# A change to a kernel

A Trainium2 kernel in raw Bass. Each change is traced through the code before it is run; then its result is given, and at the end why.

## The inputs

From the reference program:

~~~python
D_MODEL = 1024
BATCH = 1
SEQ = 512
DEPTH = 2
DA_HEADS = 8
DA_HEAD_DIM = 64
DA_WIDTH = DA_HEADS * 2 * DA_HEAD_DIM
SSD_WIDTH = D_MODEL
SSD_HEAD_DIM = 64
SSD_HEADS = SSD_WIDTH // SSD_HEAD_DIM
SSD_GROUPS = 2
SSD_STATE = 128
SSD_CONV = 4
SSD_CHUNK = 128
SSD_CONV_DIM = SSD_WIDTH + 2 * SSD_GROUPS * SSD_STATE
SW_HEADS = 16
SW_KV_HEADS = 2
SW_GQ = SW_HEADS // SW_KV_HEADS
SW_HEAD_DIM = 64
SW_WIDTH = SW_HEADS * SW_HEAD_DIM
SW_KV_WIDTH = SW_KV_HEADS * SW_HEAD_DIM
WINDOW = 128
Q_BLOCK = 128
EPS = 1e-5
N_EVEN = (DEPTH + 1) // 2
N_ODD = DEPTH // 2
EVEN_IN = 4 * DA_WIDTH + SSD_WIDTH + SSD_CONV_DIM + SSD_HEADS
EVEN_SPLITS = [DA_WIDTH, 2 * DA_WIDTH, 3 * DA_WIDTH, 4 * DA_WIDTH,
               4 * DA_WIDTH + SSD_WIDTH, 4 * DA_WIDTH + SSD_WIDTH + SSD_CONV_DIM]
ODD_IN = 2 * SW_WIDTH + 2 * SW_KV_WIDTH
ODD_SPLITS = [SW_WIDTH, SW_WIDTH + SW_KV_WIDTH, SW_WIDTH + 2 * SW_KV_WIDTH]
DEPTH_2 = 1
HEAD_DIM = 64
SB_HEADS = 4
DSA_HEADS = 4
NSA_HEADS = 4
def setup_inputs(seed=0):
    out = dict(first_inputs(seed))
    for name, value in second_inputs(seed + 1).items():
        if name != "x":
            out[name + "_2"] = value
    return out
def setup_inputs(seed=0):
    import zlib
    import numpy as np
    out = dict(_drawn_inputs(seed))
    spreads = {}
    factors = {'conv_b_a': 2.788,
     'ssd_norm_a': 3.955,
     'lambda_q1_a': 8.0,
     'lambda_k1_a': 8.0,
     'lambda_k2_a': 2.8,
     'subln_a': 6.812,
     'norm_c': 7.126,
     'b_in_c': 4.336,
     'cmp_pos_k_2': 8.0,
     'cmp_pos_v_2': 3.475,
     'norm_mem_q_2': 8.0,
     'norm_mem_kv_2': 6.816,
     'sinks_c': 4.913,
     'norm_ffn_2': 8.0}
    for name, (base, spread) in spreads.items():
        noise = np.random.default_rng([zlib.crc32(name.encode()), seed]).standard_normal(out[name].shape)
        drawn = base * np.exp(spread * noise) if base else spread * noise
        out[name] = __import__('jax').numpy.asarray(drawn.astype(out[name].dtype))
    for name, factor in factors.items():
        out[name] = (out[name] * factor).astype(out[name].dtype)
    return out
~~~

## The kernel

This version passes the check below. Parts that the changes do not touch are left out, as marked.

~~~python
import math
from contextlib import ExitStack
import concourse.bass as bass
import numpy as np
from concourse import mybir
F32 = mybir.dt.float32
F32R = mybir.dt.float32r
ALU = mybir.AluOpType
ACT = mybir.ActivationFunctionType
AXX = mybir.AxisListType.X
P = 128
D = 1024
S = 512
NT = S // P
# ... lines 15 to 25 left out
EPS_A = 1e-5
EPS_B = 1e-6
LAMBDA_INIT = 0.8 - 0.6 * math.exp(-0.3 * 0)
RAW = 3
CUT = 2
# ... lines 31 to 53 left out
STAGES = [("in_a", 33), ("in_a2", 12), ("in_a3", 8), ("out_a", 16), ("in_c", 10), ("in_c2", 8), ("out_c", 8), ("in_m", 17),
          ("in_m2", 10), ("in_m3", 14), ("cmp", 4), ("mem_kv", 4), ("up", 6),
          ("out_m", 8), ("mem_q", 1), ("mem_q2", 1), ("mem_out", 2), ("ffn_in", 2 * NFF), ("ffn_out", NFF)]
START = {}
_at = 0
for _n, _c in STAGES:
    START[_n] = _at
    _at += _c
N_UNITS = _at
def build(nc, w_dram, x_dram, mem_dram, const_dram, cols_dram, rows_dram, big_dram, out_dram):
    ctx = ExitStack()
    with ctx:
# ... lines 66 to 78 left out
        LINE = 512
        junk = sb("junk", [P, P])
        cut_hi = at("cut_hi", [P, CUT, UNIT], F32R, take(CUT * UNIT, LINE))
        cut_lo = at("cut_lo", [P, CUT, UNIT], F32R, take(CUT * UNIT, LINE))
# ... lines 83 to 90 left out
        big_row = sb("big_row", [P, D], LINE)
# ... lines 92 to 95 left out
        small = sb("small", [P, 936])
# ... lines 97 to 125 left out
        ident = const("ident")
        ss = small[:, 0:64]
        ms = small[:, 64:128]
        rs = small[:, 128:192]
        neg_half = small[:, 192:256]
        subln8 = small[:, 257:258]
        neg_lam = small[:, 290:291]
        neg_a = small[:, 258:274]
        neg_sink = small[:, 274:290]
        raw_loaded = [lasting_sem(f"raw_loaded{i}") for i in range(RAW)]
        hi_ready, lo_ready = lasting_sem("hi_ready"), lasting_sem("lo_ready")
        weights_used = lasting_sem("weights_used")
        stored = lasting_sem("stored")
        issued = [0]
        cut_before = [0]
        def stream(sp, n_cut):
            end = min(cut_before[0] + n_cut + RAW, N_UNITS)
            for u in range(issued[0], end):
                if u >= RAW:
                    sp.wait_ge(lo_ready, u - RAW + 1)
# ... lines 146 to 154 stand in the diff
            eng.wait_ge(hi_ready, u + 1)
            eng.tensor_tensor(cut_lo[:, u % CUT, :], raw[:, u % RAW, :], cut_hi[:, u % CUT, :].bitcast(F32),
                              ALU.subtract).then_inc(lo_ready, 1)
        def unit(pe, u):
            pe.wait_ge(lo_ready, u + 1)
            return cut_hi[:, u % CUT, :], cut_lo[:, u % CUT, :]
        def product(pe, out, left, right, start, stop):
            a = pe.matmul(out, left[0], right[0], start=start, stop=False)
            pe.matmul(out, left[0], right[1], start=False, stop=False)
            return a, pe.matmul(out, left[1], right[0], start=False, stop=stop)
        def run(*parts):
            n_cut = sum(p.cuts for p in parts)
            with nc.Block() as block:
                @block.sync
                def _(sp):
                    for s in old_sems:
                        sp.sem_clear(s)
                    for p in parts:
                        p.sync(sp)
                    stream(sp, n_cut)
                    for p in parts:
                        p.store(sp)
                @block.tensor
                def _(pe):
                    for p in parts:
                        for _ in p.pe(pe) or ():
                            pass
                @block.scalar
                def _(act):
                    for p in parts:
                        for _ in p.act(act) or ():
                            pass
                @block.vector
                def _(dve):
                    for p in parts:
                        for _ in p.dve(dve) or ():
                            pass
                @block.gpsimd
                def _(pool):
                    for p in parts:
                        p.pool(pool)
            end_stage(n_cut)
        def end_stage(n_cut):
            cut_before[0] += n_cut
            first_unit[0] = cut_before[0] - 1
# ... lines 200 to 202 left out
        class Part:
            cuts = 0
            def sync(self, sp):
                pass
            def store(self, sp):
# ... lines 208 to 218 left out
        const_loaded, x_loaded, small_loaded, big_loaded = (
            sem("const_loaded"), lasting_sem("x_loaded"), sem("small_loaded"), lasting_sem("big_loaded"))
# ... lines 221 to 224 left out
        class Setup(Part):
            def sync(self, sp):
                for t in range(NT):
                    sp.dma_start(x[:, t, :], x_dram[t * P:(t + 1) * P, :]).then_inc(x_tile[t], 16)
            def act(self, act):
                act.dma_start(consts[:, 0:P], const_dram[:, 0:P]).then_inc(const_loaded, 16)
                act.dma_start(cols[:, :], cols_dram).then_inc(small_loaded, 16)
                act.dma_start(rows[:, :], rows_dram.partition_broadcast(P)).then_inc(small_loaded, 16)
# ... lines 233 to 238 left out
        class Lambda(Part):
            def act(self, act):
                act.wait_ge(lam_dots, 2)
                act.activation(small[:, 334:336], small[:, 332:334], ACT.Exp).then_inc(lam_exps, 1)
                act.activation(small[:, 336:352], row("a_log"), ACT.Exp).then_inc(lam_exps, 1)
                act.wait_ge(tables_loaded, 16)
            def dve(self, dve):
# ... lines 246 to 249 left out
                dve.tensor_reduce(small[:, 332:333], scr[:, 0:64], AXX, ALU.add).then_inc(lam_dots, 1)
                dve.tensor_reduce(small[:, 333:334], scr[:, 64:128], AXX, ALU.add).then_inc(lam_dots, 1)
# ... lines 252 to 254 left out
                dve.tensor_scalar(neg_a, small[:, 336:352], -1.0, None, ALU.mult).then_inc(sub_ready, 1)
                dve.tensor_tensor(small[:, 352:353], small[:, 334:335], small[:, 335:336], ALU.subtract)\
                   .then_inc(setup_chain, 1)
                dve.wait_ge(setup_chain, 4)
                dve.tensor_scalar(neg_lam, small[:, 352:353], LAMBDA_INIT, -1.0, ALU.add, ALU.mult)\
# ... lines 260 to 263 left out
        class Norm(Part):
# ... lines 265 to 297 left out
            def beside(self, dve, t, half):
                if t and half == 0:
                    self.add_eps(dve, t - 1)
                elif t:
# ... lines 302 to 334 left out
        class Projection(Part):
            def __init__(self, tag, stage, jobs, outs, nt=NT, banks=(0, 1, 2, 3, 4, 5, 6, 7), norm=None, low="dve", beside=None):
                self.done, self.out_act, self.out_dve = sem(tag + "_done"), sem(tag + "_out_act"), sem(tag + "_out_dve")
                self.u0, self.jobs, self.outs, self.nt, self.banks = START[stage], jobs, outs, nt, banks
# ... lines 339 to 355 left out
            def all_read(self, pe):
                for who, done in (("act", self.out_act), ("dve", self.out_dve)):
                    n = sum(o[0] == who for o in self.outs)
                    if n:
                        pe.wait_ge(done, n)
# ... lines 361 to 367 left out
            def pe(self, pe):
                u, i, n_tok = self.u0, 0, self.nt * P
                for job in self.jobs:
                    if job[0] == "F":
# ... lines 372 to 382 left out
                        z.then_inc(self.done, 1)
# ... lines 384 to 390 left out
                    for k in range(KD):
                        if k % bk == 0:
                            w = unit(pe, u)
                        for t in range(self.nt):
# ... lines 395 to 399 left out
                            if k == KD - 1:
                                z.then_inc(self.done, 1)
# ... lines 402 to 405 left out
            def act(self, act):
                for f in range(self.n + 1):
                    if f < self.n:
                        cut_high(act, self.u0 + f + 1)
                    for i, (who, what, dst, arg) in enumerate(self.outs):
                        if who != "act" or self.last_unit[i] != f - 1:
                            continue
                        act.wait_ge(self.done, i + 1)
# ... lines 414 to 416 left out
                        elif what == "silu":
                            act.activation(dst, bank, ACT.Silu).then_inc(self.out_act, 1)
                        elif what == "tanh":
# ... lines 420 to 423 left out
            def dve(self, dve):
                for f in range(self.n + 1):
                    if self.low == "dve" and f < self.n:
                        cut_low(dve, self.u0 + f + 1)
                    for i, (who, what, dst, arg) in enumerate(self.outs):
                        if who != "dve" or self.last_unit[i] != f - 1:
                            continue
                        dve.wait_ge(self.done, i + 1)
# ... lines 432 to 434 left out
                        elif what == "bias":
                            dve.tensor_scalar(dst, bank, arg[0], arg[1], ALU.add, ALU.mult)\
                               .then_inc(self.out_dve, 1)
                        elif what == "conv":
# ... lines 439 to 455 left out
        class Combine(Part):
            first_bank = 0
            def __init__(self, tag, stage, y, nk, x_back=0, before=None):
                self.done, self.out_dve = sem(tag + "_done"), sem(tag + "_out_dve")
                self.u0, self.y, self.nk, self.x_back, self.before = START[stage], y, nk, x_back, before
# ... lines 461 to 467 left out
            def pe(self, pe):
                split = self.nk - CUT
# ... lines 470 to 472 left out
                for k, b in order:
# ... lines 474 to 485 left out
                    if k == self.nk - 1:
                        z.then_inc(self.done, 1)
            def dve(self, dve):
# ... lines 489 to 492 left out
                for t in range(NT):
                    for half in range(2):
                        b = 2 * t + half
                        xv = x[:, t, half * 512:(half + 1) * 512]
                        dve.wait_ge(self.done, b + 1)
# ... lines 498 to 563 left out
        def attend(tag, units, maps=1, fill=None, squares=None, lead=None):
# ... lines 565 to 570 left out
            fills = fill.n if fill else 0
            def first_turn(step):
                return min(step, n) * fill.pe_turns // n
            def turns(step):
                return sum(first_turn(step) <= f < first_turn(step + 1) for f in fill.starts) if fill else 0
            def pe_turns(step):
                return first_turn(step + 1) - first_turn(step) if fill else 0
            def out_bank(i):
                return ps[:, o_bank + i % nb_o, 0:units[i]["dv"]]
            def turn_bank(i):
                return t_bank + i % nb_t
            names = ["scored", "maxed", "expd", "mixed", "turned", "pT_out", "valued", "out", "chain",
                     "esink", "squared"]
            scored, maxed, expd, mixed, turned, pT_out, valued, out_done, dve_chain, esunk, squared = (
                sem(tag + "_" + m) for m in names)
            def score(i, m):
                return ps[:, (i % NS) * maps + m, 0:units[i]["w"]]
            def prob(i, m):
                a = ((i % NP) * maps + m) * 512
                return scr[:, a:a + units[i]["w"]]
            def pT(i):
                a = (i % NPT) * 512
                return big_row[:, a:a + 512] if maps == 2 else scr[:, 2048 + a:2560 + a]
            def stat(first, i, m=None):
                a = first + (2 * (i % 4) if maps == 2 else i % 8)
                return small[:, a:a + maps] if m is None else small[:, a + m:a + m + 1]
            NMAX, DEN, RDEN, ESINK, RATIO = 300, 308, 316, 324, 354
# ... lines 598 to 606 stand in the diff
                    elif fill:
                        fill.pool(pool)
                def pe(self, pe):
                    filler = fill.pe(pe) if fill else None
                    if lead:
                        lead.pe(pe, filler)
                    for step in range(n + LAG):
                        if step < n:
                            i, u = step, units[step]
                            if i >= NS:
                                pe.wait_ge(expd if u["mask"] is None else maxed, i - NS + 1)
                            for m in range(maps):
                                last = pe.matmul(score(i, m), u["q"][m], u["k"][m], start=True, stop=True)
                            last.then_inc(scored, 1)
                        for _ in range(pe_turns(step)):
                            next(filler, None)
                        if 2 <= step < n + 2:
                            i, u = step - 2, units[step - 2]
                            pe.wait_ge(mixed if maps == 2 else expd, i + 1)
                            if i >= nb_t:
                                pe.wait_ge(pT_out, i - nb_t + 1)
# ... lines 628 to 643 left out
                def act(self, act):
                    filler = fill.act(act) if fill else None
                    if lead:
                        lead.act(act, filler)
# ... lines 648 to 679 left out
                def dve(self, dve):
                    links = [0]
                    filler = fill.dve(dve) if fill else None
                    beside = lead.dve(dve, filler) if lead else None
                    def beside_turns(step):
                        return (min(step + 1, n) * lead.turns // n - min(step, n) * lead.turns // n) if lead else 0
                    if lead:
# ... lines 687 to 691 left out
                    for step in range(n + LAG + 1):
# ... lines 693 to 722 left out
                        if fill and step == 0:
                            fill.prepare(dve)
# ... lines 725 to 741 left out
        def attend_pairs(tag, units, width, fill=None, lead=None, rest=None):
# ... lines 743 to 748 left out
            fills = fill.n if fill else 0
            def first_turn(step):
                return min(step, fill.span or n) * fill.pe_turns // (fill.span or n)
            def turns(step):
                return sum(first_turn(step) <= f < first_turn(step + 1) for f in fill.starts) if fill else 0
            def pe_turns(step, half):
                k = first_turn(step + 1) - first_turn(step) if fill else 0
                return (k + 1) // 2 if half == 0 else k // 2
            names = ["scored", "maxed", "expd", "turned", "pT_out", "valued", "out", "chain", "esink"]
            scored, maxed, expd, turned, pT_out, valued, out_done, dve_chain, esunk = (
                sem(tag + "_" + m) for m in names)
            def score(i, m):
                return ps[:, (i % NS) * 2 + m, 0:units[i]["w"]]
            def prob(i, m):
                a = ((i % NP) * 2 + m) * width
                return scr[:, a:a + units[i]["w"]]
            def place(m):
                return m * width if joint else 0
            def pT(m):
                return scr[:, 4096 - (2 - m) * width:4096 - (1 - m) * width]
            def stat(first, i, m=None):
                a = first + 2 * (i % 4)
                return small[:, a:a + 2] if m is None else small[:, a + m:a + m + 1]
            NMAX, DEN, RDEN, ESINK = 300, 308, 316, 324
# ... lines 773 to 781 stand in the diff
                    elif fill:
                        fill.pool(pool)
                def pe(self, pe):
                    filler = fill.pe(pe) if fill else None
                    if lead:
                        lead.pe(pe, filler)
                    for step in range(n + LAG):
                        if step < n:
                            i, u = step, units[step]
                            if i >= NS:
                                pe.wait_ge(expd if u["mask"] is None else maxed, i - NS + 1)
                            if "ready" in u:
                                pe.wait_ge(*u["ready"])
                            if "halves" in u:
                                for m in range(2):
                                    for half in u["halves"]:
                                        last = pe.matmul(score(i, m), u["q"][m], half, start=half is u["halves"][0],
                                                         stop=half is u["halves"][-1])
                            else:
                                for m in range(2):
                                    last = pe.matmul(score(i, m), u["q"][m], u["k"][m], start=True, stop=True)
# ... lines 803 to 832 left out
                def act(self, act):
                    filler = fill.act(act) if fill else None
                    if lead:
                        lead.act(act, filler)
# ... lines 837 to 870 left out
                def dve(self, dve):
                    links = [0]
                    filler = fill.dve(dve) if fill else None
                    beside = lead.dve(dve, filler) if lead else None
                    def beside_turns(step):
                        return lead.rounds(step + 1) - lead.rounds(step) if lead else 0
                    if lead:
# ... lines 878 to 882 left out
                    for step in range(n + LAG + 1):
# ... lines 884 to 920 left out
                        if fill and step == 0:
                            fill.prepare(dve)
# ... lines 923 to 937 left out
        dt_T = small[:, 400:912]
# ... lines 939 to 956 left out
        units = []
# ... lines 958 to 965 left out
        first_attention = attend("da", units, maps=2, fill=fill_a, squares=lambda i: ss[:, i % NT * 8 + i // NT:i % NT * 8 + i // NT + 1])
        dta = small[:, 400:464]
        dtv = small[:, 464:528]
        decays = small[:, 528:720]
# ... lines 970 to 974 left out
        class GateFill(Part):
# ... lines 976 to 981 left out
            def act_turn(self, act):
# ... lines 983 to 986 left out
                if j >= 0:
                    act.wait_ge(fill_g.done, j + 1)
# ... lines 989 to 995 left out
        class DtAndScale(Part):
# ... lines 997 to 1002 left out
            def act(self, act):
                nabs = small[:, 784:848]
# ... lines 1005 to 1022 left out
            def dve(self, dve):
                v, nabs, relu = small[:, 720:784], small[:, 784:848], small[:, 848:912]
# ... lines 1025 to 1052 left out
        def times_dt(eng, t, done):
            eng.tensor_tensor(xdt[:, t, :].rearrange("p (h d) -> p h d", h=SSD_H),
                              xs_tok[:, t, :].rearrange("p (h d) -> p h d", h=SSD_H),
                              dtv[:, t * 16:(t + 1) * 16].unsqueeze(2).broadcast_to([P, SSD_H, SSD_P]),
                              ALU.mult).then_inc(done, 1)
# ... lines 1058 to 1060 left out
        run_cols = small[:, 784:848]
# ... lines 1062 to 1159 left out
        class Chunks(Part):
# ... lines 1161 to 1244 left out
            def dve(self, dve):
# ... lines 1246 to 1257 left out
                for i in range(8):
# ... lines 1259 to 1279 left out
                    elif c == 0:
# ... lines 1281 to 1294 left out
        class OutA(Part):
            u0, n = START["out_a"], dict(STAGES)["out_a"]
# ... lines 1297 to 1303 left out
            done, out_dve = sem("out_a_done"), sem("out_a_out_dve")
# ... lines 1305 to 1319 left out
            def columns(self, pe, half, v, order):
                w = None
                for k, t in order:
# ... lines 1323 to 1344 left out
                    if k == 15:
                        z.then_inc(self.done, 1)
# ... lines 1347 to 1374 left out
            def act(self, act):
# ... lines 1376 to 1385 left out
                act.dma_start(big_row[:, :], big_dram[0, :].partition_broadcast(P)).then_inc(big_loaded, 16)
# ... lines 1387 to 1405 left out
            def add(self, dve, half, t):
                dve.wait_ge(self.done, NT * half + t + 1)
# ... lines 1408 to 1451 left out
        norm_c = Norm("norm_c", x, NT, EPS_A, "norm_c", part(12288, [NT, D]), out_a.ready,
                      first=START["in_c"], after=out_a)
# ... lines 1454 to 1468 left out
        class Stacks:
# ... lines 1470 to 1472 left out
            def later_act(self, act, f):
# ... lines 1474 to 1487 left out
                elif 2 <= i < 10:
# ... lines 1489 to 1518 left out
        units = []
# ... lines 1520 to 1534 left out
        run(Setup(), norm_a, first_projection, Lambda(), Emptied(first_projection), first_attention, gates, DtAndScale(), TokenMajor(), Chunks(), out_a, norm_c,
            in_c, KeyCopies(),
            Emptied(in_c, 8), attend_pairs("sw", units, 2 * P, fill=fill_c, rest=stacks))
# ... lines 1538 to 1541 left out
        class RowNorm(Part):
# ... lines 1543 to 1558 left out
            def scale(self, dve, t):
                dve.wait_ge(self.rooted, t + 1)
                dve.scalar_tensor_tensor(x[:, t, :], x[:, t, :], rs[:, 32 + t:33 + t], big_row[:, :],
# ... lines 1562 to 1566 left out
            def beside(self, dve, t, half):
                if t == 0:
                    dve.wait_ge(big_loaded, self.loads)
                elif half == 0:
# ... lines 1571 to 1576 left out
            def store(self, sp):
                if self.storing:
                    for t in range(NT):
                        sp.wait_ge(self.scaled, t + 1)
                        sp.dma_start(out_dram[t * P:(t + 1) * P, :], x[:, t, :]).then_inc(stored, 16)
                    sp.wait_ge(stored, 16 * NT)
        class TwoNorms(Norm):
            def __init__(self, tag, eps_x, eps, gain, xs, after, first):
                super().__init__(tag, x, NT, eps, gain, xs, after.ready, first=first, after=after)
                self.weighted, self.squared_x, self.eps_in, self.both, self.root_x, self.x_out = (
                    sem(tag + m) for m in ("_weighted", "_squared_x", "_eps_in", "_both", "_root_x", "_x_out"))
                self.eps_x = eps_x
            def weigh(self, eng, t):
                eng.wait_ge(*self.ready(t))
                eng.tensor_tensor(self.xs[:, t, :], x[:, t, :], big_row[:, :], ALU.mult).then_inc(self.weighted, 1)
# ... lines 1592 to 1625 left out
            def beside(self, dve, t, half):
                if t == 0 and half == 0:
                    dve.wait_ge(big_loaded, 16)
                elif half == 0:
# ... lines 1630 to 1643 left out
            def later(self, dve, f):
# ... lines 1645 to 1648 left out
                if 0 <= t < NT:
                    dve.wait_ge(self.root_x, 1)
                    dve.scalar_tensor_tensor(x[:, t, :], x[:, t, :], rs[:, 32 + t:33 + t], big_row[:, :],
                                             ALU.mult, ALU.mult).then_inc(self.x_out, 1)
        norm_m = TwoNorms("norm_m", EPS_A, EPS_B, "norm_mix", part(12288, [NT, D]), out_c, START["in_m"])
# ... lines 1654 to 1667 left out
        class Mixer(Part):
            n = cuts = dict(STAGES)["in_m"]
            u0 = START["in_m"]
            done, plain_act, plain_dve = sem("in_m_done"), sem("in_m_plain_act"), sem("in_m_plain_dve")
# ... lines 1672 to 1684 left out
            def emptied(self, eng, i):
# ... lines 1686 to 1688 left out
                elif i < N_FT:
# ... lines 1690 to 1700 left out
            def pe(self, pe):
                for j in range(N_FT):
# ... lines 1703 to 1705 left out
                    for k in range(KD):
                        if j == 0:
                            pe.wait_ge(norm_m.out_lo, k + 1)
# ... lines 1709 to 1712 left out
                    z.then_inc(self.done, 1)
                for t in range(NT):
                    self.emptied(pe, N_FT + t - 6)
                for k in range(KD):
                    if k % 2 == 0:
                        w = unit(pe, self.u0 + N_FT + k // 2)
                    for t in range(NT):
# ... lines 1720 to 1723 left out
                        if k == KD - 1:
                            z.then_inc(self.done, 1)
            def act(self, act):
                act.wait_ge(norm_m.squared, NT)
                for f in range(self.n + 1):
# ... lines 1729 to 1731 left out
                    if 0 <= j < N_ROPE:
                        act.wait_ge(self.done, j + 1)
# ... lines 1734 to 1737 left out
                    elif j < N_FT and j % 2 and j > 0:
                        act.wait_ge(self.done, j + 1)
# ... lines 1740 to 1756 left out
            def dve(self, dve):
                for f in range(self.n + 1):
# ... lines 1759 to 1761 left out
                    if 0 <= j < N_ROPE:
                        dve.wait_ge(self.done, j + 1)
# ... lines 1764 to 1771 left out
                    elif 0 <= j < N_FT and j % 2 == 0:
                        dve.wait_ge(self.done, j + 1)
# ... lines 1774 to 1777 left out
                    norm_m.later(dve, f)
                for t in range(NT):
                    dve.wait_ge(self.done, N_FT + t + 1)
                    dve.tensor_copy(tv[:, t, :], self.bank(N_FT + t)).then_inc(self.plain_dve, 1)
        run(turn_c, out_c, norm_m, Mixer())
        gates_done, widx_done = sem("gates_done"), sem("widx_done")
        sa_names = ["sb_z", "sb_nabs", "sb_exp", "sb_ln", "sb_sp", "sb_sum", "sb_w", "sb_o", "sb_out"]
        sb_z, sb_nabs, sb_exp, sb_ln, sb_sp, sb_sum, sb_w, sb_o, sb_out = (sem(m) for m in sa_names)
# ... lines 1786 to 1792 left out
        fill_m2 = Projection("in_m2", "in_m2", [("F",)] * 10,
# ... lines 1794 to 1806 left out
        class StickBreaking(Part):
            cuts = fill_m2.n
            def pool(self, pool):
                fill_m2.pool(pool)
            def pe(self, pe):
                filler = fill_m2.pe(pe)
# ... lines 1813 to 1815 left out
                def logits(h):
                    qh, kh = (ft[h % 2 * 64:h % 2 * 64 + 64, a + h // 2, :] for a in (11, 13))
                    if h >= 2:
                        pe.wait_ge(sb_out, 4 * (h - 1))
# ... lines 1820 to 1857 left out
            def act(self, act):
                filler = fill_m2.act(act)
# ... lines 1860 to 1896 left out
            def dve(self, dve):
                filler = fill_m2.dve(dve)
# ... lines 1899 to 1906 left out
                        dve.wait_ge(sb_sum_of, 4 * h + b + 1)
                        dve.tensor_copy(spl(spl_hi, h, b, b), nab[:, b, b * P:S]).then_inc(sb_hi, 1)
                    for b in range(NT):
                        dve.wait_ge(sb_hi, 4 * h + b + 1)
                        dve.tensor_tensor(spl(spl_lo, h, b, b), nab[:, b, b * P:S], spl(spl_hi, h, b, b).bitcast(F32),
                                          ALU.subtract).then_inc(sb_sp, 1)
                for mask, name in ((ident_r, "ident"), (strict_r, "strict_neg"), (ge_r, "neg_ge"), (ones_r, "neg_ones")):
                    dve.tensor_copy(mask, const(name)).then_inc(sb_masks, 1)
                for t in range(NT):
                    dve.tensor_scalar(tv[:, t, 448:452], tv[:, t, 448:452], 1.0 / 16, None, ALU.mult)\
                       .then_inc(widx_done, 1)
                for _ in range(3):
                    next(filler)
                softplus(0)
                for h in range(4):
                    next(filler)
                    next(filler)
                    for t in range(NT):
                        dve.wait_ge(sb_o, 4 * h + 4)
                        dve.tensor_copy(o_abc[:, t, h * 64:(h + 1) * 64], sb_out_bank(h, t)).then_inc(sb_out, 1)
                    if h < 3:
# ... lines 1928 to 1934 stand in the diff
        ix_scored, ix_relu, ix_sum, ix_top, ix_sel, gate_m2 = (
            sem(m) for m in ("ix_scored", "ix_relu", "ix_sum", "ix_top", "ix_sel", "gate_m2"))
        fill_m3 = Projection("in_m3", "in_m3", [("F",)] * 14,
                             [("act", "tanh", gm[:, 10 + j, :], 0.5) for j in range(14)], banks=(6, 7), low="pool")
        def selected(t):
            return sel[:, sel_at[t]:sel_at[t] + (t + 1) * P]
        def relu_of(t, h):
            return scr[:, relu_at[t][h]:relu_at[t][h] + (t + 1) * P]
# ... lines 1943 to 1949 stand in the diff
        gelued = at("gelued", [32, 256], F32, H_PLACE + 2048)[:, :]
        cm_zero, cm_diag, cm_blocks, cm_hi, cm_lo, cm_hid, cm_gelu, cm_turned, cm_hidden, cm_two, cm_out = (
            sem(m) for m in ("cm_zero", "cm_diag", "cm_blocks", "cm_hi", "cm_lo", "cm_hid", "cm_gelu", "cm_turned",
                             "cm_hidden", "cm_two", "cm_out"))
        def make_blocks(pool):
            pool.wait_ge(ix_scored, 12)
            pool.memset(blocks, 0.0).then_inc(cm_zero, 1)
            pool.wait_ge(cm_zero, 1)
            src = ft[:, 10, :].rearrange("p (n j) -> p j n", j=16)
            for half in range(2):
                pool.tensor_tensor(blocks[:, half * 16:half * 16 + 16, 0:N_CMP], src[:, :, half:half + N_CMP],
                                   col("pos", half * 16, 16).unsqueeze(2).broadcast_to([P, 16, N_CMP]),
                                   ALU.add).then_inc(cm_blocks, 1)
        mem_x = part(5632, [2, D])
        mem_loaded = sem("mem_loaded")
        class Selection:
            span = 17
            costs = [w + 187 if r < P // 8 else w // 4 for w in (256, 384, 512) for r in range(P // 8 + 1)]
# ... lines 1968 to 1976 stand in the diff
                    if f == 7:
                        make_blocks(pool)
            def pe(self, pe, filler):
                for t in range(1, NT):
                    w = (t + 1) * P
                    for h in range(4):
                        i = 4 * (t - 1) + h
# ... lines 1984 to 1989 stand in the diff
                    next(filler)
# ... lines 1991 to 1996 stand in the diff
                    act.wait_ge(ix_scored, i + 1)
                    if i == 11:
                        act.wait_ge(ix_sum, 4)
                    act.activation(relu_of(t, h), ps[:, i % 6, 0:(t + 1) * P], ACT.Relu).then_inc(ix_relu, 1)
                for t in range(NT):
                    act.activation(tv[:, t, 452:464], tv[:, t, 452:464], ACT.Tanh, scale=0.5).then_inc(gates_done, 1)
                for j in range(10):
                    act.activation(gm[:, j, :], gm[:, j, :], ACT.Tanh, scale=0.5).then_inc(gate_m2, 1)
            def dve(self, dve, filler):
                sums = tops = 0
                next(filler)
                for t in range(1, NT):
                    w = (t + 1) * P
                    acc = const("causal")[:, S - w:S]
                    for h in range(4):
                        dve.wait_ge(ix_relu, 4 * (t - 1) + h + 1)
                        if sums % 4:
                            dve.wait_ge(ix_sum, sums)
                        dve.scalar_tensor_tensor(selected(t), relu_of(t, h), tv[:, t, 448 + h:449 + h], acc,
                                                 ALU.mult, ALU.add).then_inc(ix_sum, 1)
# ... lines 2017 to 2024 left out
                for t in range(1, NT):
                    score = selected(t)
                    for r in range(P // 8):
                        top = small[:, 912 + 8 * (r % 2):920 + 8 * (r % 2)]
# ... lines 2029 to 2037 left out
        units = []
# ... lines 2039 to 2048 left out
        class Compression(Part):
            n = cuts = 4
            pe_turns = 32
            u0 = START["cmp"]
            def pe(self, pe):
                pe.wait_ge(cm_lo, 1)
                for q in range(4):
                    w = unit(pe, self.u0 + q)
                    for l in range(8):
# ... lines 2058 to 2064 left out
                        if q * 8 + l == 31:
                            z.then_inc(cm_hid, 1)
# ... lines 2067 to 2072 left out
                pe.matmul(ps[:, 6, 0:32], col("w2", 0, P), hid_k, start=True, stop=True)
                pe.matmul(ps[:, 7, 0:64], hid_v4, col("w2", P, 64), start=True, stop=True).then_inc(cm_two, 1)
            def act(self, act):
                act.wait_ge(fill_m3.done, fill_m3.n)
# ... lines 2077 to 2083 left out
                act.wait_ge(cm_hid, 1)
# ... lines 2085 to 2087 left out
            def dve(self, dve):
# ... lines 2089 to 2096 left out
                dve.tensor_copy(hid_k, ps[:, 6, P:P + 32]).then_inc(cm_hidden, 1)
# ... lines 2098 to 2100 left out
                dve.tensor_copy(kc_T, ps[:, 6, 0:32]).then_inc(cm_out, 1)
                dve.wait_ge(cm_diag, 1)
                for h in range(4):
                    rows_h = slice(32 * h, 32 * h + 32)
                    dve.tensor_copy(vc_diag[rows_h, h * 64:(h + 1) * 64], ps[rows_h, 7, 0:64]).then_inc(cm_out, 1)
        class GatesThenBlocks(Part):
            n = cuts = fill_m3.n + Compression.n
            u0, blocks, rest = fill_m3.u0, Compression(), 12
            pe_turns, span = KD * (fill_m3.n - 1) + rest + Compression.pe_turns, None
            starts = (*range(0, KD * (fill_m3.n - 1), KD), KD * (fill_m3.n - 1) + 2,
                      KD * fill_m3.n, *range(KD * (fill_m3.n - 1) + rest, KD * (fill_m3.n - 1) + rest + Compression.pe_turns, KD))
            def pe(self, pe):
                yield from fill_m3.pe(pe)
                for _ in range(self.rest):
                    yield
                yield from self.blocks.pe(pe)
            def act(self, act):
                gate_turns = fill_m3.act(act)
                for _ in range(fill_m3.n):
                    next(gate_turns)
                    yield
                for _ in gate_turns:
                    pass
                yield from self.blocks.act(act)
            def dve(self, dve):
                for _ in range(fill_m3.n):
                    yield
                yield from self.blocks.dve(dve)
        for t in range(NT):
            w = (t + 1) * P
            for h in (0, 2):
                units.append(dict(q=[token(ft[r, h // 2, :], t) for r in HALVES], k=[ft[r, 6, 0:w] for r in HALVES],
                                  w=w, mask=selected(t) if t else const("causal")[:, S - w:S], slope=[1.0, 1.0],
                                  v=[[tv[:, b, 256:320]] * 2 for b in range(t + 1)],
# ... lines 2135 to 2141 stand in the diff
            sem(m) for m in cs_names)
        cs_flat, cs_turned_p = scr[:, 0:512], scr[:, 512:1024]
        cs_p = cs_flat.rearrange("p (i n) -> p i n", n=32)
        cs_p4 = cs_flat.rearrange("p (t h n) -> p t h n", t=NT, h=4)
        cs_max, cs_den = small[:, 816:832], small[:, 832:848]
        def per_row(a):
            return a.unsqueeze(2).broadcast_to([P, 16, 32])
        def per_tile(name):
            return const(name).rearrange("p (t n) -> p t n", t=NT).unsqueeze(2).broadcast_to([P, NT, 4, 32])
        norm_kv = Norm("norm_kv", mem_x, 2, EPS_B, "norm_mem_kv", scr[:, 1024:3072].rearrange("p (t d) -> p t d", t=2),
                       lambda t: (mem_loaded, 16))
        mem_kT, mem_v = part(25088, [2, 256]), part(25600, [2, 256])
        fill_kv = Projection(
            "mem_kv", "mem_kv", [("F",)] * 2 + [("T", 256, 4)],
            [("act", "copy", mem_kT[:, 0, :], 1.0), ("dve", "copy", mem_kT[:, 1, :], 1.0),
             ("act", "copy", mem_v[:, 0, :], 1.0), ("dve", "copy", mem_v[:, 1, :], 1.0)], nt=2, banks=(0, 1, 5, 6),
            norm=norm_kv)
        class CompressedKeys(Part):
            cuts = fill_kv.n
            def pe(self, pe):
                filler = fill_kv.pe(pe)
                def fill_unit():
                    for _ in range(KD):
                        next(filler)
                for i in range(16):
                    t, h = i // 4, i % 4
                    hp = (h % 2) * 64
                    at_s = (2 * t + h // 2) * 32
                    last = pe.matmul(ps[:, h % 2, at_s:at_s + 32], ft[hp:hp + 64, 4 + h // 2, t * P:(t + 1) * P],
                                     kc_T[hp:hp + 64, :], start=True, stop=True)
                last.then_inc(cs_scored, 1)
                pe.wait_ge(cs_shifted, 1)
                norm_kv.pe(pe)
                fill_unit()
                pe.wait_ge(cs_prob, 1)
                for t in range(NT):
                    last = pe.transpose(ps[:, 4, t * P:(t + 1) * P], cs_flat[:, t * P:(t + 1) * P], ident)
                last.then_inc(cs_turned, 1)
                fill_unit()
                pe.wait_ge(cs_pT, 1)
                for t in range(NT):
                    last = pe.matmul(ps[:, 2 + t // 2, t % 2 * 256:(t % 2 + 1) * 256],
                                     cs_turned_p[:, t * P:(t + 1) * P], vc_diag, start=True, stop=True)
                    if t % 2:
                        last.then_inc(cs_valued, 1)
                for _ in filler:
                    pass
            def act(self, act):
                norm, filler = norm_kv.act(act), fill_kv.act(act)
                next(norm)
                act.wait_ge(cs_shifted, 1)
                act.activation(cs_flat, cs_flat, ACT.Exp).then_inc(cs_exp, 1)
                next(filler)
                for _ in norm:
                    pass
                act.wait_ge(cs_turned, 1)
                act.activation(cs_turned_p, ps[:, 4, :], ACT.Copy).then_inc(cs_pT, 1)
                for _ in filler:
                    pass
            def pool(self, pool):
                norm_kv.pool(pool)
            def dve(self, dve):
                links = [0]
# ... lines 2205 to 2214 left out
                dve.tensor_tensor(cs_p, cs_p, per_row(cs_max), ALU.subtract).then_inc(cs_shifted, 1)
                norm = norm_kv.dve(dve)
                next(norm)
                dve.wait_ge(cs_exp, 1)
                link(dve.tensor_tensor(cs_p4, cs_p4, per_tile("cmp01"), ALU.mult))
                link(dve.tensor_reduce(cs_den, cs_p, AXX, ALU.add))
                link(dve.tensor_scalar(cs_den, cs_den, 1e-30, None, ALU.max))
                link(dve.reciprocal(cs_den, cs_den))
                gate = tv[:, :, 452:464].rearrange("p t (h g) -> p t h g", g=3)[:, :, :, 0]
                den4 = cs_den.rearrange("p (t h) -> p t h", t=NT)
                link(dve.tensor_tensor(den4, den4, gate, ALU.mult))
                dve.tensor_tensor(cs_p, cs_p, per_row(cs_den), ALU.mult).then_inc(cs_prob, 1)
                for _ in norm:
                    pass
                filler = fill_kv.dve(dve)
                next(filler)
                next(filler)
                for i in range(2):
                    dve.wait_ge(cs_valued, i + 1)
                    dve.tensor_tensor(o_abc[:, 2 * i:2 * i + 2, 512:768], ps[:, 2 + i, :].rearrange("p (t d) -> p t d", t=2),
# ... lines 2235 to 2241 stand in the diff
                      lambda k: (o_parts[0][:, k, :], o_parts[1][:, k, :]), 6)
        up_done, up_gated, up_added, up_last, merged_hi, merged_lo = (
            sem(m) for m in ("up_done", "up_gated", "up_added", "up_last", "merged_hi", "merged_lo"))
        m_sum = scr[:, 0:4096].rearrange("p (j s) -> p j s", j=8)
        m_new = part(6144, [4, S])
        class Up(Part):
            cuts, nk = 6, 8
            u0 = START["up"]
            out_lo = merged_lo
            def wait_bank(self, pe, b):
                pe.wait_ge(up_gated, 17 + b)
            def pe(self, pe):
                pe.wait_ge(turn_o.out_lo, 6)
                for i in range(24):
                    half, br, j = i // 12, i // 4 % 3, i % 4
                    if j == 0:
                        w = unit(pe, self.u0 + i // 4)
                    if i >= 8:
                        pe.wait_ge(up_gated, i - 7)
                    for k in range(2):
# ... lines 2262 to 2319 left out
        norm_q = Norm("norm_q", x, NT, EPS_B, "norm_mem_q", part(0, [NT, D]), out_m.ready,
                      first=START["mem_q"], after=out_m)
        run(turn_o, up, out_m, norm_q, Projection("mem_q", "mem_q", [("F",)],
# ... lines 2323 to 2325 left out
        units = []
# ... lines 2327 to 2334 left out
        memory_attention = attend_pairs("mem", units, 2 * P, fill=fill_q)
# ... lines 2336 to 2339 left out
        norm_f = Norm("norm_f", x, NT, EPS_B, "norm_ffn", part(0, [NT, D]), mem_out.ready,
                      first=START["ffn_in"], after=mem_out)
# ... lines 2342 to 2344 left out
        class FeedForward(Part):
            done, silu, prod, hi, lo = (sem(m) for m in ("ff_done", "ff_silu", "ff_prod", "ff_hi", "ff_lo"))
            cuts = 2 * NFF
            u0 = START["ffn_in"]
            def pe(self, pe):
                for i in range(2 * NFF):
# ... lines 2351 to 2360 left out
                    z.then_inc(self.done, 1)
            def act(self, act):
                for j in range(NFF + 1):
                    if j < NFF:
                        cut_high(act, self.u0 + 2 * j + 1)
                        act.wait_ge(self.done, 2 * j + 1)
# ... lines 2367 to 2373 left out
            def dve(self, dve):
                for j in range(NFF + 1):
                    if j < NFF:
                        cut_low(dve, self.u0 + 2 * j + 1)
                        cut_low(dve, self.u0 + 2 * j + 2)
                        dve.wait_ge(self.done, 2 * j + 2)
# ... lines 2380 to 2395 left out
        run(memory_attention, Outputs(memory_attention), turn_m, mem_out, norm_f, FeedForward(),
# ... lines 2397 to 2519 left out
~~~

## The check

Each version is built for the chip and then run in the instruction-level simulator with its race detector on. The run must end, and the outputs must be finite and agree with the reference within bounds. A version can fail by a data race, a semaphore race, a deadlock, NaN or inf, wrong values, a read of memory that it has not written, or a refusal by the build. The simulator fills memory that was never written with NaN and refuses most reads of bytes that still belong to an earlier tile. The race detector takes semaphore waits and drains, with what follows from them, as order. Queue order serves between TensorE's matmuls and transposes, except in the row-tile case below; on another engine it does not order a compute instruction's write after an earlier compute instruction's read, whatever the distance. It also counts as data races, when nothing orders them, two engines on one PSUM bank and 32-partition quadrant, reads included; two matmuls from different row tiles of one tiling mode into one bank and quadrant; and two Pool instructions in which different Q7 cores both read or both write the same 16 partitions, the cores being counted from each operand's start partition. A wait on an engine's compute instruction covers its earlier compute instructions. Most reads of SBUF or PSUM bytes last written under another tensor's name are refused, padding included.

## Change 1, to the kernel above

~~~diff
--- before.py
+++ after.py
@@ -146,9 +146,12 @@
                 sp.dma_start(raw[:, u % RAW, :], w_dram[u]).then_inc(raw_loaded[u % RAW], 16)
             issued[0] = max(issued[0], end)
         first_unit = [0]
+        last_read = {}
         def cut_high(act, u):
             act.wait_ge(raw_loaded[u % RAW], 16 * (u // RAW + 1))
-            if u - CUT >= first_unit[0]:
+            if u in last_read:
+                act.wait_ge(*last_read[u])
+            elif u - CUT >= first_unit[0]:
                 act.wait_ge(weights_used, u - CUT + 1)
             act.activation(cut_hi[:, u % CUT, :], raw[:, u % RAW, :], ACT.Copy).then_inc(hi_ready, 1)
         def cut_low(eng, u):
@@ -598,9 +601,6 @@
             class Attention(Part):
                 cuts = fills
                 squares_done = squared, n
-                def sync(self, sp):
-                    if lead:
-                        lead.sync(sp)
                 def pool(self, pool):
                     if lead:
                         lead.pool(pool, fill)
@@ -773,9 +773,6 @@
             class Pairs(Part):
                 cuts = fills
                 outputs = out_done, n
-                def sync(self, sp):
-                    if lead:
-                        lead.sync(sp)
                 def pool(self, pool):
                     if lead:
                         lead.pool(pool, fill)
@@ -1928,7 +1925,6 @@
                         softplus(h + 1)
                 for _ in filler:
                     pass
-        run(StickBreaking())
         sel = arena[:, 25088:26624]
         sel_at = (None, 0, 256, 640)
         relu_at = ((), (0, 256, 512, 768), (1024, 1408, 1792, 2176), (2560, 3072, 3584, 0))
@@ -1943,7 +1939,7 @@
         blocks = part(1024, [32, 32])
         block_hi = at("block_hi", [P, 32, 32], F32R, H_PLACE)
         block_lo = at("block_lo", [P, 32, 32], F32R, HL_PLACE)
-        hid_k = small[:, 0:32]
+        hid_k = small[:, 848:880]
         hid_v4 = small[:, 400:528]
         kc_T = small[:, 528:560]
         vc_diag = small[:, 560:816]
@@ -1968,9 +1964,6 @@
             def rounds(self, step):
                 share = sum(self.costs) * min(step, self.span) // self.span
                 return sum(sum(self.costs[:r + 1]) <= share for r in range(len(self.costs)))
-            def sync(self, sp):
-                sp.dma_start(mem_x, mem_dram.rearrange("(t p) d -> p t d", p=P)).then_inc(mem_loaded, 16)
-                sp.dma_start(big_row[:, :], big_dram[1, :].partition_broadcast(P)).then_inc(big_loaded, 16)
             def pool(self, pool, fill):
                 for f in range(1, fill.n + 1):
                     cut_low(pool, fill.u0 + f)
@@ -1984,6 +1977,8 @@
                         hp = (h % 2) * 64
                         if i >= 6:
                             pe.wait_ge(ix_relu, i - 5)
+                        elif i == 5:
+                            pe.wait_ge(sb_out, 16)
                         pe.matmul(ps[:, i % 6, 0:w], ft[hp:hp + 64, 2 + h // 2, t * P:(t + 1) * P],
                                   ft[hp:hp + 64, 7, 0:w], start=True, stop=True).then_inc(ix_scored, 1)
                 for _ in range(KD):
@@ -1991,6 +1986,9 @@
                 pe.wait_ge(ix_relu, 12)
                 pe.wait_ge(gates_fixed, 1)
             def act(self, act, filler):
+                act.wait_ge(norm_m.x_out, NT)
+                act.dma_start(big_row[:, :], big_dram[1, :].partition_broadcast(P)).then_inc(big_loaded, 16)
+                act.dma_start(mem_x, mem_dram.rearrange("(t p) d -> p t d", p=P)).then_inc(mem_loaded, 16)
                 next(filler)
                 for i in range(12):
                     t, h = 1 + i // 4, i % 4
@@ -2135,7 +2133,7 @@
                                   out=o_abc[:, t, 256 + h * 64:256 + (h + 2) * 64]))
                 if t:
                     units[-1]["mask_ready"] = (ix_sel, t)
-        run(attend_pairs("swa", units, S, fill=GatesThenBlocks(), lead=Selection()))
+        other_attentions = attend_pairs("swa", units, S, fill=GatesThenBlocks(), lead=Selection())
         cs_names = ["cs_scored", "cs_chain", "cs_shifted", "cs_exp", "cs_prob", "cs_turned", "cs_pT", "cs_valued",
                     "cs_out"]
         cs_scored, cs_chain, cs_shifted, cs_exp, cs_prob, cs_turned, cs_pT, cs_valued, cs_out = (
@@ -2235,7 +2233,9 @@
                                       o_abc[:, 2 * i:2 * i + 2, 512:768], ALU.add).then_inc(cs_out, 1)
                 for _ in filler:
                     pass
-        run(CompressedKeys())
+        last_read[START["in_m3"] + 1] = fill_m2.done, fill_m2.n
+        last_read[START["mem_kv"] + 1] = cm_hid, 1
+        run(StickBreaking(), other_attentions, CompressedKeys())
         o_parts = halves("o_abc", ARENA, ARENA + 3072, 6)
         recycle()
         turn_o = Turn("om", lambda t, k: o_abc[:, t, k * P:(k + 1) * P],
~~~

### Trace

1. Hunks in order.
 - `cut_high`: a unit listed in `last_read` waits on that semaphore instead of `weights_used`. Touches `cut_hi` slots.
 - `Attention.sync` and `Pairs.sync` removed, so a lead no longer gets a turn on SP.
 - `run(StickBreaking())` removed.
 - `hid_k` moves from `small[:, 0:32]` to `small[:, 848:880]`.
 - `Selection.sync` removed. Its two DMAs (`mem_x`, `big_row`) go to the ACT queue behind `norm_m.x_out`.
 - `Selection.pe`: the score matmul i = 5 waits `sb_out` 16.
 - `run(attend_pairs("swa", ...))` becomes the name `other_attentions`.
 - `run(CompressedKeys())` becomes one run of three parts, with `last_read` entries for `in_m3`+1 and `mem_kv`+1.
 In effect two block ends vanish: StickBreaking to swa, and swa to CompressedKeys.

2. `last_read`. `in_m3` unit 1 reuses the `cut_hi` slot of u-2, the last `in_m2` unit. It waits `fill_m2.done` 10, which `z.then_inc(self.done, 1)` raises on the last product of each F job. TensorE matmuls complete in program order, so slot u-2 has been read. `mem_kv` unit 1 reuses the slot of the last `cmp` unit and waits `cm_hid` 1, raised at `q * 8 + l == 31`, the last product of that unit. Both guards name the right reader. `cut_lo` follows, since `cut_low` waits `hi_ready` u+1.

3. Could the first of these hang? In Selection, `next(filler)` on ACT cuts `in_m3`+1 before any Relu, while PE starts that filler only after 12 score matmuls. `fill_m2.done` is reached inside StickBreaking, which precedes on PE, so ACT is not held by its own later Relu.

4. Stream. `n_cut` is now 10 + 18 + 4 = 32, and `issued` runs to `cut_before + 32 + 3`. SP waits `lo_ready` per raw slot as before, and no other SP work precedes it except the clears. These units are consecutive in `STAGES`.

5. Do two engines increment `lo_ready` out of order? Selection's pool cuts `fill.u0 + f` up to f = 18, which is `mem_kv` unit 0. `fill_kv` keeps `low="dve"`, so DVE cuts `mem_kv`+1. DVE gets there only after `for _ in norm: pass`, and `norm_kv.pool` follows the cuts on the Pool queue. Whether DVE waits on Pool inside Norm is in lines left out. The StickBreaking side likewise depends on the unprinted `low` of `fill_m2`. Not decided by printed lines.

6. The moved DMAs. `big_row` was last read in the norm_m run, which ends in its own block, and `x_out` reaches NT there. No `recycle()` is printed between that run and the creation of `gates_done`, so the semaphore still seems to hold. `mem_x` occupies arena 5632 to 7680. What StickBreaking keeps there is left out. DMAs on ACT are legal (HWDGE).

7. `hid_k` at 848:880. Neighbours are `vc_diag` 560:816, `cs_max` and `cs_den` 816:848, and `top` from 912. No overlap. DVE writes it with `dve.tensor_copy(hid_k, ...)` under the same name `small`, before PE reads it. The old place lay in `ss`, which `norm_kv` may write early. The move closes that.

8. PSUM between StickBreaking and Selection: i = 5 waits `sb_out` 16, which orders it after DVE's copies. Banks 0 to 4 depend on `sb_out_bank` and the `sb_z` banks, left out. Undecided.

9. swa to CompressedKeys, PSUM. The `cs` scores go to banks 0 and 1. PE has waited `expd` for all 24 units (`pe.wait_ge` before each transpose turn is the attend pattern), so the score banks have been read. PE waits `cs_shifted` before norm and fill matmuls, and DVE's swa work is earlier on its queue, so that wait covers it. `sel` overlaps `mem_kT` and `mem_v`, but these are written after `fill_kv.done`, later than all masked scores. These places close.

10. SBUF operands of the first new neighbour on PE. `CompressedKeys.pe` begins with
 `last = pe.matmul(ps[:, h % 2, ...], ft[...], kc_T[hp:hp + 64, :], ...)` for i = 0 to 15, with no wait in front. Who writes `kc_T` = `small[:, 528:560]`? `dve.tensor_copy(kc_T, ps[:, 6, 0:32]).then_inc(cm_out, 1)` in `Compression.dve`. Earlier the end of the swa block lay between them. Is any PE wait on `cm_out` or on a later DVE instruction left?

11. Order on PE by hand. `pe_turns` = 8·13 + 12 + 32 = 148, and Selection consumes 8 turns, so all 112 + 12 + 32 counted turns are spent. `first_turn(24)` = 148, so they end at step 23. The tail of `Compression.pe` is the `w2` products with `.then_inc(cm_two, 1)`. That tail lies behind `cm_hid` and the `hid_k` copies (`cm_hidden`), after the 32 counted turns, so it comes when the filler is drained. The DVE copy into `kc_T` reads bank 6, the output of that PE product, and so comes after `cm_two`. After `cm_two`, no wait is printed in `Compression.pe`. The next printed PE wait is `pe.wait_ge(cs_shifted, 1)`, behind the 16 readers of `kc_T`.

12. Can an indirect edge help? If the drain sits after the step loop, PE goes from `cm_two` straight to the `kc_T` matmuls, while DVE must still see `cm_two` and copy. If the drain sits within steps 24 to n+LAG-1, a later wait on a DVE-made semaphore might cover the copy. Lines 803 to 832 are left out. `vc_diag` is different: its PE reader waits `cs_prob` and `cs_pT`, which follow `cm_out` on DVE.

13. Other space: `scr` 1024:3072 is `norm_kv`'s `xs` and also holds swa probabilities. `next(norm)` on ACT precedes `act.wait_ge(cs_shifted, 1)`. If that first turn writes `xs`, the last PE transposes of `prob` could still be reading it. The body of Norm is left out, and so is what ACT waits for at the end of `attend_pairs`, so this stays open.

14. Weighing. The semaphore question of step 5 is only possible. The `kc_T` read is the first access with a writer on another engine and no printed wait, and the detector would call it unordered. It also comes before the `xs` question has any certain line. The forecast is a data race between the DVE copy into `kc_T` and the first compressed-key score matmuls. A pass would need a covering DVE wait in the unseen end of `attend_pairs`.

Verdict before the run: it fails with a data race (chance of passing: 34 in 100).

### Result

The version failed with a data race.

~~~text
RaceCondition: Single-core race (core 0)
WRITE(small_62) without proper synchronization with prior op READ(small_62) which is PE instruction #4889, but this WRITE is only synchronized with PE instructions through #4880.
Prior Instruction I-9578 :  PE Matmult out=[dt.float32@ps_set+128:[[4096, 128], [1, 32]]] in=[dt.float32@small_62_set+528:[[936, 64], [1, 32]], dt.float32@arena_54_set+2304:[[26624, 64], [1, 128]]] start_tensor_calc=True stop_tensor_calc=True tile_size=(64, 128) tile_position=(0, 0) 
Current Instruction I-10963 : DVE TensorCopy wait:S[cm_two]>=1 out=[dt.float32@small_62_set+528:[[936, 128], [1, 32]]] in=[dt.float32@ps_set+3072:[[4096, 128], [1, 32]]]  update:S[cm_out]++1
~~~

## Trying a fix

Steps 10 to 12 found it: the DVE copy I-10963 into `kc_T`, `small_62_set+528`, is ordered only behind PE #4880, while the score matmul I-9578, PE #4889, already reads it. PE needs `cm_out` 5 before its scores; that covers `vc_diag` too.

~~~diff
--- before.py
+++ after.py
@@ -2162,4 +2162,5 @@
                     for _ in range(KD):
                         next(filler)
+                pe.wait_ge(cm_out, 5)
                 for i in range(16):
                     t, h = i // 4, i % 4
~~~

The printed copies raise `cm_out` once for `kc_T` and four times for `vc_diag`, so 5 is reachable and places the scores after both. DVE needs nothing from `CompressedKeys.pe` to get there, so a deadlock is unlikely. Two open questions weigh more: the `lo_ready` order between Pool and DVE from step 5, and the reuse of `scr` 1024:3072 from step 13. Both rest on left-out lines, and the first fault may have hidden either. Chance of passing: 72 in 100.

The patched version passed the check.

The pass confirms that the missing wait was the only fault the check met. The patch, not run on a chip, cures it but adds more order than needed. "PE needs `cm_out` 5" is too strong: the `kc_T` copy raises the first printed count, and `vc_diag`'s copies already precede `cs_prob`. With 5, the scores must also come after those four copies, which they do not read. A wait for 1 there would do if no left-out line raises `cm_out`.

## Why change 1 failed

The rule that decides the case, from the Trainium skill's architecture page, is that engines run independently and only semaphores order them. Before the change, the block end between `run(attend_pairs("swa", ...))` and `run(CompressedKeys())` stood between writer and reader. A chip would be harmed too: PE can read `kc_T` before it is written.

The trace in hindsight. Steps 10 and 11 decided it and hold. Step 12's doubt, whether a wait in the left-out lines covers the copy, is settled by the message: none did. Step 12 also holds for `vc_diag`: its reader is ordered through `cs_prob`. Steps 5, 6, 8, 9 and 13 rested partly on left-out lines or an assumed pattern. The patched version changes nothing at the places of steps 5, 8 and 13, so its pass closes those doubts for the checker.

To carry over. When separate `run` blocks are merged, list each buffer that both parts touch and at least one of them writes, and each PSUM bank that two engines touch, reads included. For each, find what orders the later access after the earlier one: a wait, direct or through other engines, or a drain, a block end or queue order where that serves.
